# A change to a kernel

A Trainium2 kernel in raw Bass. Each change is traced through the code before it is run; then its result is given, and at the end why.

## The inputs

From the reference program:

~~~python
D_MODEL = 1024
BATCH = 1
SEQ = 512
DEPTH = 2
N_MIXERS = 2
N_A_LAYERS = (DEPTH + 1) // 2
N_B_LAYERS = DEPTH // 2
CONV_KERNEL = 31
POOL_WINDOWS = (2, 4, 8, 16)
N_POOL_GROUPS = len(POOL_WINDOWS)
POOL_GROUP_DIM = D_MODEL // N_POOL_GROUPS
D_FF = ((8 * D_MODEL // 3 + 127) // 128) * 128
FFN_CONV_KERNEL = 3
RMS_EPS = 1e-6
LN_EPS = 1e-5
kernel_name = "hybrid_conformerconv_msnpool_convffn"
_drawn_inputs = setup_inputs
def setup_inputs(seed: int = 0) -> dict:
    key = jax.random.key(seed)
    ks = jax.random.split(key, 24)
    f32 = jnp.float32
    D, G, Cg = D_MODEL, N_POOL_GROUPS, POOL_GROUP_DIM
    nrm = lambda k, shape, sc: jax.random.normal(k, shape, f32) * sc
    gain = lambda k, shape: 1.0 + 0.05 * jax.random.normal(k, shape, f32)
    return {
        "x": jax.random.normal(ks[0], (BATCH, SEQ, D), f32),
        "norm_mix": gain(ks[1], (DEPTH, D)),
        "norm_ffn": gain(ks[2], (DEPTH, D)),
        "conv_w_pw1": nrm(ks[3], (N_A_LAYERS, D, 2 * D), D ** -0.5),
        "conv_b_pw1": nrm(ks[4], (N_A_LAYERS, 2 * D), 0.02),
        "conv_w_dw": nrm(ks[5], (N_A_LAYERS, CONV_KERNEL, D), CONV_KERNEL ** -0.5),
        "conv_b_dw": nrm(ks[6], (N_A_LAYERS, D), 0.02),
        "conv_ln_g": gain(ks[7], (N_A_LAYERS, D)),
        "conv_ln_b": nrm(ks[8], (N_A_LAYERS, D), 0.02),
        "conv_w_pw2": nrm(ks[9], (N_A_LAYERS, D, D), D ** -0.5),
        "conv_b_pw2": nrm(ks[10], (N_A_LAYERS, D), 0.02),
        "pool_w": nrm(ks[11], (N_B_LAYERS, G, Cg, Cg), Cg ** -0.5),
        "pool_b": nrm(ks[12], (N_B_LAYERS, D), 0.02),
        "pool_scale": gain(ks[13], (N_B_LAYERS, D)),
        "ffn_w_up": nrm(ks[14], (DEPTH, D, 2 * D_FF), D ** -0.5),
        "ffn_w_dw": nrm(ks[15], (DEPTH, FFN_CONV_KERNEL, D_FF), FFN_CONV_KERNEL ** -0.5),
        "ffn_b_dw": nrm(ks[16], (DEPTH, D_FF), 0.02),
        "ffn_w_down": nrm(ks[17], (DEPTH, D_FF, D), D_FF ** -0.5),
        "final_norm": gain(ks[18], (D,)),
    }
def setup_inputs(seed=0):
    import zlib
    import numpy as np
    out = dict(_drawn_inputs(seed))
    spreads = {}
    factors = {'conv_b_pw1': 4.253,
     'conv_ln_b': 5.035,
     'conv_b_pw2': 3.193,
     'pool_b': 4.289,
     'ffn_b_dw': 4.644}
    for name, (base, spread) in spreads.items():
        noise = np.random.default_rng([zlib.crc32(name.encode()), seed]).standard_normal(out[name].shape)
        drawn = base * np.exp(spread * noise) if base else spread * noise
        out[name] = __import__('jax').numpy.asarray(drawn.astype(out[name].dtype))
    for name, factor in factors.items():
        out[name] = (out[name] * factor).astype(out[name].dtype)
    return out
~~~

## The kernel

This version passes the check below. Parts that the changes do not touch are left out, as marked.

~~~python
import concourse.bass as bass
from concourse import mybir
from contextlib import ExitStack
P = 128
D = 1024
T = 512
FF = 2816
KD = D // P
KF = FF // P
UNIT = 8 * 2 * P
HALF = UNIT // 2
DOWN_K = KF // 2
DOWN_UNIT = DOWN_K * P
POOL_UNIT = 2 * 2 * 2 * P
TAPS = 31
PAD = TAPS - 1
WINDOWS = (2, 4, 8, 16)
GROUP = D // len(WINDOWS)
BLOCKS = T // P
HT = T // 2
BAND = 3 * P
START = 16
BAND_COLS = len(WINDOWS) * (BAND + START)
RMS_EPS = 1e-6
# ... lines 25 to 35 stand in the diff
M_UP[1] = M_POOL + 1
M_DOWN[1] = M_UP[1] + UP_STEPS
DRAINED_PW1, DRAINED_UP = 0, (PW1_STEPS, PW1_STEPS + UP_STEPS)
X_PW2, X_DOWN, X_POOL = 0, (KD, 3 * KD), 2 * KD
H_IN, H_PW2, H_DOWN, H_POOL = 0, KD, 2 * KD, 3 * KD
Q_IN, Q_PW2, Q_DOWN, Q_POOL = 0, KD, (2 * KD, 4 * KD), 3 * KD
S_IN, S_PW2, S_DOWN, S_POOL = 0, KD + 1, (2 * (KD + 1), 4 * (KD + 1)), 3 * (KD + 1)
# ... lines 43 to 65 stand in the diff
    ctx = ExitStack()
    with ctx:
        at = [nc.sbuf_base]
        def place(name, shape, dt, offset=None):
            size = 4
            for n in shape[1:]:
                size *= n
            size = (size + 31) // 32 * 32
            if offset is None:
                offset = at[0]
                at[0] += size
            return nc.alloc_sbuf_tensor_at(name, shape, dt, offset=offset)
        at[0] = (at[0] + 31) // 32 * 32
        par = place("par", [P, N_COLS], f32)
        ident = place("ident", [P, P], f32)
        ones = place("ones", [P, P], f32)
        mean_w = place("mean_w", [P, P], f32)
# ... lines 83 to 91 left out
        U_HI = at[0]
# ... lines 93 to 95 left out
        H_HI = at[0]
        h_hi = place("h_hi", [P, KD, T], f32r)
        H_LO = at[0]
        h_lo = place("h_lo", [P, KD, T], f32r)
        w_raw = [place(f"w_raw{s}", [P, UNIT], f32) for s in range(2)]
        w_hi = [place(f"w_hi{s}", [P, UNIT], f32r) for s in range(2)]
        w_lo = [place(f"w_lo{s}", [P, UNIT], f32r) for s in range(2)]
        rms = place("rms", [P, T], f32)
        sumsq = place("sumsq", [P, T], f32)
        sq = place("sq", [P, 2, T], f32)
        ACT_IN = at[0]
        act_in = place("act_in", [P, 2, 2 + T], f32)
        y = place("y", [P, 2, T], f32)
# ... lines 109 to 129 stand in the diff
        band = place("band", [P, BAND_COLS], f32r, ACT_IN)
        map_hi = place("map_hi", [P, BLOCKS, D], f32r, U_HI)
        map_lo = place("map_lo", [P, BLOCKS, D], f32r, U_HI + BLOCKS * D * 4)
        pool_sq = place("pool_sq", [P, KD, T], f32, U_HI + 2 * BLOCKS * D * 4)
        out_sb = place("out_sb", [P, KD, T], f32, U_HI)
        bank = [ctx.enter_context(nc.psum_tensor(f"bank{b}", [P, T], f32)) for b in range(8)]
        def sem(name):
            return ctx.enter_context(nc.semaphore(name))
        def sems(name, n=2):
# ... lines 139 to 148 stand in the diff
        stat_mm, root_done, rms_ready = sem("stat_mm"), sem("root_done"), sem("rms_ready")
        tok_root, tok_factor = sem("tok_root"), sem("tok_factor")
# ... lines 151 to 162 stand in the diff
        tap2_done, tap1_done, conv3_done = sems("tap2_done"), sems("tap1_done"), sems("conv3_done")
        silu_done, act_scaled = sems("silu_done"), sems("act_scaled")
        u_rounded, u_split = sems("u_rounded"), sems("u_split")
        band_loaded, band_rounded, pool_vecs = sem("band_loaded"), sem("band_rounded"), sem("pool_vecs")
        shifted = sem("shifted")
        map_mm, map_rounded, map_split = sem("map_mm"), sem("map_rounded"), sem("map_split")
        window_mm, start_scaled, start_added = sem("window_mm"), sem("start_scaled"), sem("start_added")
        half_mm, half_updated, half_squared = sem("half_mm"), sem("half_updated"), sem("half_squared")
        half_stat, half_root, half_factor, half_spread = sem("half_stat"), sem("half_root"), sem("half_factor"), sem("half_spread")
        out_ready = sem("out_ready")
        def col(name, i, n=1):
            return par[:, bass.ds(COL[name] + i, n)]
        def flat(ap):
            return ap.rearrange("p a t -> p (a t)")
        def chunk(tensor, c):
# ... lines 178 to 183 stand in the diff
        @block.sync
        def _(sp):
            sp.dma_start(par[:, :], vecs).then_inc(par_loaded, 16)
            sp.dma_start(x_res[:, 0:2, :], x_in[:, 0:2, :]).then_inc(x_loaded[0], 16)
            def load_step(source, first, m, columns):
                for s in range(2):
                    sp.wait_ge(w_split[s], m)
                    sp.dma_start(w_raw[s][:, 0:columns], source[first + s]).then_inc(raw_loaded[s], 16)
            sp.dma_start(w_raw[0][:, 0:HALF], w_pw1[0][:, 0:HALF]).then_inc(half_loaded, 16)
            sp.dma_start(w_raw[0][:, HALF:UNIT], w_pw1[0][:, HALF:UNIT]).then_inc(raw_loaded[0], 16)
            for q in range(1, 4):
# ... lines 195 to 202 stand in the diff
                if layer == 1:
                    for t in range(2):
                        sp.wait_ge(u_split[t], UP_STEPS)
                    sp.dma_start(band_raw[:, :], band_in).then_inc(band_loaded, 16)
                    load_step(w_pool, 0, M_POOL, POOL_UNIT)
                with sp.Fori(0, UP_STEPS) as i:
                    load_step(w_up, 2 * i + 2 * UP_STEPS * layer, M_UP[layer] + i, UNIT)
                with sp.Fori(0, DOWN_STEPS) as e:
                    load_step(w_down, 2 * e + 2 * DOWN_STEPS * layer, M_DOWN[layer] + e, DOWN_UNIT)
            for h in range(2):
                for c in range(KD):
                    sp.wait_ge(out_ready, KD * h + c + 1)
                    sp.dma_start(out[:, c, h * HT:(h + 1) * HT], out_sb[:, c, h * HT:(h + 1) * HT]).then_inc(out_stored, 16)
            sp.wait_ge(out_stored, 16 * 2 * KD)
        @block.gpsimd
        def _(pool):
            nc.gpsimd.memset(ones[:, :], 1.0).then_inc(consts_set, 1)
            nc.gpsimd.memset(mean_w[:, :], 1.0 / D).then_inc(consts_set, 1)
            nc.gpsimd.memset(eps[:, 0:1], RMS_EPS).then_inc(consts_set, 1)
# ... lines 222 to 233 stand in the diff
                act.wait_ge(raw_loaded[s], 16 * (m + 1))
                act.wait_ge(unit_done[s], m)
                nc.scalar.activation(w_hi[s][:, 0:columns], w_raw[s][:, 0:columns], ACT.Copy).then_inc(w_rounded[s], 1)
            def round_x(c, norm, s_index, t):
                act.wait_ge(summed, s_index)
                nc.scalar.activation(sq[:, t, :], chunk(x_res, c), ACT.Square).then_inc(squared, 1)
                if norm is not None:
                    nc.scalar.activation(chunk(h_hi, c), chunk(x_res, c), ACT.Copy, scale=col(norm, c)).then_inc(h_rounded, 1)
# ... lines 242 to 248 left out
            for c in range(KD):
                act.wait_ge(x_loaded[c // 2], 16)
                nc.scalar.activation(h_hi[:, c, :], x_res[:, c, :], ACT.Copy, scale=col("mix0", c)).then_inc(h_rounded, 1)
                if c == 1:
                    act.wait_ge(half_loaded, 16)
                    nc.scalar.activation(w_hi[0][:, 0:HALF], w_raw[0][:, 0:HALF], ACT.Copy).then_inc(half_rounded, 1)
                    act.wait_ge(raw_loaded[0], 16)
                    nc.scalar.activation(w_hi[0][:, HALF:UNIT], w_raw[0][:, HALF:UNIT], ACT.Copy).then_inc(w_rounded[0], 1)
                if c >= 2:
                    square_in(c - 2)
            act.wait_ge(raw_loaded[1], 16)
# ... lines 260 to 266 stand in the diff
                nc.scalar.activation(warm[:, :], eps[:, 0:1], ACT.Sqrt)
            def root_by_token(n, offset):
                nc.scalar.activation(root_tok[:, :], bank[BANK_SUM][:, 0:BLOCKS], ACT.Sqrt, scale=1.0 / D, bias=eps[:, offset:offset + 1]).then_inc(tok_root, 1)
# ... lines 270 to 306 stand in the diff
                nc.scalar.activation(dev_sq[:, c, :], conv_out[:, c, :], ACT.Square).then_inc(dev_squared, 1)
            act.wait_ge(dev_summed, 1)
            root_by_token(0, 1)
            nc.scalar.activation(warm[:, :], eps[:, 0:1], ACT.Silu)
            for c in range(KD):
                act.wait_ge(normed, c + 1)
                nc.scalar.activation(conv_out[:, c, :], conv_out[:, c, :], ACT.Silu, scale=col("ln_g", c), bias=col("ln_b", c)).then_inc(swished, 1)
# ... lines 314 to 324 left out
            def up_step(layer, i, columns, first=False):
# ... lines 326 to 329 left out
                for t in range(2):
                    act.wait_ge(drained[t], f + i + 1)
                    w = COL["ffn_dw"] + 4 * (layer * KF + t) + 8 * i
                    nc.scalar.activation(y[:, t, :], act_in[:, t, 2:2 + T], ACT.Identity,
                                         scale=par[:, bass.ds(w + 2, 1)], bias=par[:, bass.ds(w + 3, 1)]).then_inc(tap2_done[t], 1)
# ... lines 335 to 397 left out
        def _(dve):
            V = nc.vector
            def split_unit(s, m, columns):
                dve.wait_ge(w_rounded[s], m + 1)
                V.tensor_tensor(w_lo[s][:, 0:columns], w_raw[s][:, 0:columns], as_f32(w_hi[s][:, 0:columns]), SUB).then_inc(w_split[s], 1)
# ... lines 403 to 417 left out
            for c in range(KD):
                dve.wait_ge(x_loaded[c // 2], 16)
                dve.wait_ge(h_rounded, H_IN + c + 1)
                V.scalar_tensor_tensor(h_lo[:, c, :], x_res[:, c, :], col("mix0", c), as_f32(h_hi[:, c, :]), MUL, SUB).then_inc(h_split, 1)
                if c == 1:
                    dve.wait_ge(half_rounded, 1)
                    V.tensor_tensor(w_lo[0][:, 0:HALF], w_raw[0][:, 0:HALF], as_f32(w_hi[0][:, 0:HALF]), SUB).then_inc(half_split, 1)
                    dve.wait_ge(w_rounded[0], 1)
                    V.tensor_tensor(w_lo[0][:, HALF:UNIT], w_raw[0][:, HALF:UNIT], as_f32(w_hi[0][:, HALF:UNIT]), SUB).then_inc(w_split[0], 1)
            split_unit(1, M_PW1, UNIT)
            for c in range(KD):
# ... lines 429 to 437 stand in the diff
                V.reciprocal(root_tok[:, :], root_tok[:, :]).then_inc(tok_factor, 1)
            dve.wait_ge(consts_set, CONSTS)
            dve.wait_ge(ident_loaded, 16)
# ... lines 441 to 497 stand in the diff
            clear_sums()
            spread_factors(0)
            dve.wait_ge(spread_mm, 1)
            def split_v(c):
                dve.wait_ge(v_rounded, c + 1)
                V.tensor_tensor(v_lo[:, c, :], conv_out[:, c, :], as_f32(v_hi[:, c, :]), SUB).then_inc(v_split, 1)
            for c in range(KD):
                V.tensor_tensor(conv_out[:, c, :], conv_out[:, c, :], bank[BANK_SUM][:, :], MUL).then_inc(normed, 1)
# ... lines 506 to 514 left out
                        V.scalar_tensor_tensor(x_res[:, c, :], bank[2 * s + t][:, :], col("b_pw2", c), x_res[:, c, :], ADD, ADD).then_inc(x_updated, 1)
# ... lines 516 to 557 left out
            for layer in range(DEPTH):
                if layer == 1:
# ... lines 560 to 574 left out
                    for c in range(KD):
                        w = WINDOWS[c // 2]
                        src, gain = bank[BANKS_WINDOW[c]], pool_gain[:, c:c + 1]
# ... lines 578 to 619 left out
        def _(pe):
            M = nc.tensor
            def three_passes(dst, s, w_at, hi, lo, start, stop):
                a, b = w_hi[s][:, w_at:w_at + P], w_lo[s][:, w_at:w_at + P]
                M.matmul(dst, a, hi, start=start, stop=False)
                M.matmul(dst, a, lo, start=False, stop=False)
                return M.matmul(dst, b, hi, start=False, stop=stop)
            def unit(s, m, hi, lo, before=None, whole=True):
                if whole:
                    pe.wait_ge(w_split[s], m + 1)
                for k in range(KD):
                    if before:
                        before(k)
                    for t in range(2):
                        last = three_passes(bank[2 * s + t][:, :], s, (2 * k + t) * P, hi[:, k, :], lo[:, k, :], k == 0, k == KD - 1)
                last.then_inc(unit_done[s], 1)
            def wait_drained(banks, count):
                for b in banks:
                    pe.wait_ge(drained[b], count)
            def sum_channels(n):
                pe.wait_ge(summed, (KD + 1) * (n + 1))
                M.matmul(bank[BANK_SUM][:, :], ones[:, :], sumsq[:, :], start=True, stop=True).then_inc(stat_mm, 1)
            def h_chunks(first, at_once):
                def before(k):
                    if k == 0 or k >= at_once:
                        pe.wait_ge(h_split, first + max(k + 1, at_once))
                return before
            def v_chunks(first):
# ... lines 648 to 676 stand in the diff
                return last
            def spread_blocks(dst, factors, blocks):
                for j in blocks:
                    last = M.matmul(dst[:, j * P:(j + 1) * P], factors[:, j:j + 1].broadcast_to([P, P]), ident[:, :], start=True, stop=True, skip_group_check=True)
                return last
            def spread(n):
                pe.wait_ge(tok_factor, n + 1)
                spread_blocks(bank[BANK_SUM], root_tok, range(BLOCKS)).then_inc(spread_mm, 1)
# ... lines 685 to 687 left out
            def first_chunks(k):
# ... lines 689 to 691 left out
                if k == KD // 2:
                    pe.wait_ge(w_split[0], M_PW1 + 1)
            def first_norm(k):
                if k == 4:
                    sum_channels(0)
            def second_norm(k):
                if k == 5:
                    pe.wait_ge(summed, (KD + 1) * 4)
# ... lines 700 to 711 stand in the diff
            for i in range(PW1_STEPS):
                for s in range(2):
# ... lines 714 to 725 stand in the diff
                sum_by_token(dev_sq[:, 2 * pair, :], start=pair == 0, stop=False)
            for c in (KD - 2, KD - 1):
                pe.wait_ge(dev_squared, c + 1)
                last = sum_by_token(dev_sq[:, c, :], start=False, stop=c == KD - 1)
            last.then_inc(dev_summed, 1)
# ... lines 731 to 744 left out
            def stat_half(h):
                dst = bank[BANKS_LAST[h][1]]
                pe.wait_ge(half_squared, h + 1)
                for b in range(2):
                    at_block = slice((2 * h + b) * P, (2 * h + b + 1) * P)
                    M.matmul(dst[:, b:b + 1], sumsq[:, at_block], ones[:, 0:1], start=b == 0, stop=False, skip_group_check=True)
                    last = M.matmul(dst[:, b:b + 1], sq[:, 1, at_block], ones[:, 0:1], start=False, stop=True, skip_group_check=True)
# ... lines 752 to 755 left out
            def last_half(h):
                dst, at_half = bank[BANKS_LAST[h][0]][:, h * HT:(h + 1) * HT], slice(h * HT, (h + 1) * HT)
                if h == 0:
                    pe.wait_ge(x_updated, X_DOWN[1] + KD - 2)
                for s in range(2):
                    pe.wait_ge(w_split[s], M_DOWN[1] + KD)
                    for k in range(DOWN_K):
                        kk = s * DOWN_K + k
                        last = three_passes(dst, s, k * P, u_hi[:, kk, at_half], u_lo[:, kk, at_half], kk == 0, kk == KF - 1)
# ... lines 765 to 770 left out
            def down_step(layer, j, tiles=2):
                for t in range(tiles):
# ... lines 773 to 775 left out
                    for s in range(2):
# ... lines 777 to 779 left out
                        for k in range(DOWN_K):
                            kk = s * DOWN_K + k
                            last = three_passes(bank[t][:, :], s, k * P, u_hi[:, kk, :], u_lo[:, kk, :], kk == 0, kk == KF - 1)
                        last.then_inc(unit_done[s], 1)
            for layer in range(DEPTH):
                if layer == 1:
                    for group in range(len(WINDOWS)):
                        slot = group // 2
# ... lines 788 to 793 left out
                        for j in range(BLOCKS):
                            for k in range(2):
                                c, at_w = 2 * group + k, ((group % 2) * 2 + k) * GROUP
                                tok_hi, tok_lo = h_hi[:, c, j * P:(j + 1) * P], h_lo[:, c, j * P:(j + 1) * P]
                                hi, lo = w_hi[slot][:, at_w:at_w + GROUP], w_lo[slot][:, at_w:at_w + GROUP]
                                first = M.matmul(map_bank(group, j), tok_hi, hi, start=k == 0, stop=False)
# ... lines 800 to 802 left out
                                last = M.matmul(map_bank(group, j), tok_lo, hi, start=False, stop=k == 1)
# ... lines 804 to 808 left out
                    for c in range(KD):
                        group, dst = c // 2, bank[BANKS_WINDOW[c]]
# ... lines 811 to 816 left out
                        parts = [m[:, j, c * P:(c + 1) * P] for j in range(BLOCKS) for m in (map_hi, map_lo)]
# ... lines 818 to 824 left out
                        for n in range(2):
                            last = M.matmul(dst[:, 0:START], parts[n], band[:, at_start:at_start + START], start=False, stop=n == 1, skip_group_check=True)
# ... lines 827 to 842 left out
def _columns(v):
    return v.reshape(-1, P).T
def _bands():
    import numpy as np
    token, position = np.arange(P)[:, None], np.arange(2 * P)[None, :]
    bands = [np.concatenate([np.zeros((P, P)), ((position >= token) & (position < token + w)) - w * (position == token)], axis=1) for w in WINDOWS]
    starts = [(position == token)[:, :START] * np.maximum(w - 1 - token, 0) for w in WINDOWS]
    return np.concatenate(bands + starts, axis=1).astype(np.float32)
def kernel(**inputs):
    import numpy as np
# ... lines 853 to 864 stand in the diff
    up = a["ffn_w_up"].reshape(DEPTH, KD, P, 2, UP_STEPS, 2 * P).transpose(0, 4, 3, 2, 1, 5).reshape(DEPTH * 2 * UP_STEPS, P, UNIT)
    down = a["ffn_w_down"].reshape(DEPTH, 2, DOWN_K, P, DOWN_STEPS, P).transpose(0, 4, 1, 3, 2, 5).reshape(DEPTH * 2 * DOWN_STEPS, P, DOWN_UNIT)
    pool = a["pool_w"][0].reshape(2, 2, 2, P, 2 * P).transpose(0, 3, 1, 2, 4).reshape(2, P, POOL_UNIT)
    arrays = {
        "x": a["x"][0].reshape(T, KD, P).transpose(2, 1, 0),
# ... lines 870 to 876 stand in the diff
    args = [nc.dram_tensor(k, v.shape, mybir.dt.float32, kind="ExternalInput").ap() for k, v in arrays.items()]
    out = nc.dram_tensor("out", (P, KD, T), mybir.dt.float32, kind="ExternalOutput").ap()
    build(nc, *args, out)
    r = run_bass_kernel_spmd(nc, [arrays], core_ids=[0])
    return np.ascontiguousarray(r.results[0]["out"].transpose(2, 1, 0).reshape(1, T, D))
~~~

## The check

Each version is built for the chip and then run in the instruction-level simulator with its race detector on. The run must end, and the outputs must be finite and agree with the reference within bounds. A version can fail by a data race, a semaphore race, a deadlock, NaN or inf, wrong values, a read of memory that it has not written, or a refusal by the build. The simulator fills memory that was never written with NaN and refuses most reads of bytes that still belong to an earlier tile.

## Change 1, to the kernel above

~~~diff
--- before.py
+++ after.py
@@ -25,11 +25,13 @@
 LN_EPS = 1e-5
 DEPTH = 2
 PW1_STEPS = 4
+CONV_UNITS = 8
 PW2_STEPS = 2
 UP_STEPS = KF // 2
 DOWN_STEPS = KD
 M_PW1 = 0
-M_PW2 = M_PW1 + PW1_STEPS
+M_CONV = M_PW1 + PW1_STEPS
+M_PW2 = M_CONV + CONV_UNITS // 4
 M_UP = [M_PW2 + PW2_STEPS, 0]
 M_DOWN = [M_UP[0] + UP_STEPS, 0]
 M_POOL = M_DOWN[0] + DOWN_STEPS
@@ -43,23 +45,23 @@
 COL = {}
 _at = 0
 for _name, _n in [("mix0", KD), ("mix1", KD), ("ffn0", KD), ("ffn1", KD), ("final", KD), ("b_pw1", 2 * KD),
-                  ("b_dw", KD), ("ln_g", KD), ("ln_b", KD), ("b_pw2", KD), ("pool_b", KD), ("pool_s", KD),
-                  ("w_dw", KD * TAPS), ("ffn_dw", DEPTH * KF * 4)]:
+                  ("b_dw", KD // 2), ("b_conv", CONV_UNITS), ("ln_g", KD), ("ln_b", KD), ("b_pw2", KD), ("pool_b", KD), ("pool_s", KD),
+                  ("w_dw", KD // 2 * TAPS), ("ffn_dw", DEPTH * KF * 4)]:
     COL[_name] = _at
     _at += _n
 N_COLS = _at
-PE_TAPS = [12, 12, 12, 15]
-DIAG_TAPS = [12, 12]
-EXTRA_TAPS = PE_TAPS[3] - DIAG_TAPS[1]
-SPLIT_TAPS = 26
-EARLY_TAPS = 22
+SHIFTS = (TAPS + 1) // 2
+HALF_CH = P // 2
+EVEN = (PAD + T) // 2
+EVEN_PITCH = EVEN + 1
+CONV_SLOT = (2, 0, 1, 3)
 BANK_SUM, BANK_MEAN = 4, 7
 BANK_IDLE = 3
 BANKS_LAST = [(1, 4, 5), (2, 6, 7)]
-BANKS_CONV = [(5, 6), (5, 6), (5, 6), (0, 1)]
+BANKS_ACC, BANKS_VAL = (4, 5), (6, 7)
 BANKS_MAP = [(2, 3), (5, 6), (7, 0), (2, 3)]
 BANKS_WINDOW = (4, 1, 5, 6, 7, 4, 5, 6)
-def build(nc, x_in, vecs, ident_in, band_in, w_pw1, w_pw2, w_up, w_down, w_pool, out):
+def build(nc, x_in, vecs, ident_in, band_in, w_pw1, w_conv, w_pw2, w_up, w_down, w_pool, out):
     f32, f32r = mybir.dt.float32, mybir.dt.float32r
     ALU, ACT = mybir.AluOpType, mybir.ActivationFunctionType
     MUL, ADD, SUB = ALU.mult, ALU.add, ALU.subtract
@@ -109,21 +111,16 @@
         v_hi, v_lo = u_lo[:, 0:KD, :], u_lo[:, KD:2 * KD, :]
         conv_out = place("conv_out", [P, KD, T], f32, U_HI)
         o = U_HI + KD * T * 4
-        glu = place("glu", [P, 2, PAD + T], f32, o)
-        glu_hi = place("glu_hi", [P, 4, PAD + T], f32r, o + 4352)
-        glu_lo = place("glu_lo", [P, 4, PAD + T], f32r, o + 4352 + 8704)
-        val, gate = y, act_in[:, :, 2:2 + T]
-        o_taps = o + 5 * 4352
-        tap_hi = place("tap_hi", [P, KD * TAPS], f32r, o_taps)
-        tap_lo = place("tap_lo", [P, KD * TAPS], f32r, o_taps + 1024)
-        o_diag = [o_taps + 2048, o_taps + 2048 + 4 * DIAG_TAPS[0] * P * 4]
-        diag_hi = [[place(f"diag_hi{q}{t}", [P, DIAG_TAPS[q], P], f32r, o_diag[q] + t * DIAG_TAPS[q] * P * 4)
-                    for t in range(2)] for q in range(2)]
-        diag_lo = [[place(f"diag_lo{q}{t}", [P, DIAG_TAPS[q], P], f32r, o_diag[q] + (2 + t) * DIAG_TAPS[q] * P * 4)
-                    for t in range(2)] for q in range(2)]
-        assert o_diag[1] + 4 * DIAG_TAPS[1] * P * 4 <= U_HI + 2 * KF * T * 4
-        extra_hi, extra_lo = [[place(f"extra_{part}{t}", [P, EXTRA_TAPS, P], f32r, H_LO + (2 * n + t) * EXTRA_TAPS * P * 4)
-                               for t in range(2)] for n, part in enumerate(("hi", "lo"))]
+        glu = place("glu", [P, 4, PAD + T + 2], f32, o)
+        glu_last = place("glu_last", [P, 2, PAD + T + 2], f32, o + 8704)
+        even_hi = place("even_hi", [P, 12, EVEN_PITCH], f32r, o + 13056)
+        even_lo = place("even_lo", [P, 12, EVEN_PITCH], f32r, o + 2 * 13056)
+        gate = act_in[:, :, 2:2 + T]
+        o += 3 * 13056
+        w_raw += [place("w_raw2", [P, UNIT], f32, o), place("w_raw3", [P, UNIT], f32, H_LO)]
+        w_hi += [place("w_hi2", [P, UNIT], f32r, o + 8192), place("w_hi3", [P, UNIT], f32r, H_HI)]
+        w_lo += [place("w_lo2", [P, UNIT], f32r, o + 16384), place("w_lo3", [P, UNIT], f32r, H_HI + 8192)]
+        assert o + 24576 <= U_HI + 2 * KF * T * 4
         dev_sq = place("dev_sq", [P, KD, T], f32, H_HI)
         in_sq = place("in_sq", [P, KD, T], f32, U_HI)
         band_raw = place("band_raw", [P, BAND_COLS], f32, ACT_IN)
@@ -139,10 +136,10 @@
             return [sem(f"{name}{i}") for i in range(n)]
         par_loaded, ident_loaded, out_stored = sem("par_loaded"), sem("ident_loaded"), sem("out_stored")
         x_loaded = sems("x_loaded", 4)
-        raw_loaded = sems("raw_loaded")
-        w_rounded = sems("w_rounded")
-        w_split = sems("w_split")
-        unit_done = sems("unit_done")
+        raw_loaded = sems("raw_loaded", 4)
+        w_rounded = sems("w_rounded", 4)
+        w_split = sems("w_split", 4)
+        unit_done = sems("unit_done", 4)
         drained = sems("drained", 4)
         x_updated, h_rounded, h_split = sem("x_updated"), sem("h_rounded"), sem("h_split")
         squared, summed = sem("squared"), sem("summed")
@@ -151,12 +148,9 @@
         spread_mm, spread_read = sem("spread_mm"), sem("spread_read")
         half_loaded, half_rounded, half_split = sem("half_loaded"), sem("half_rounded"), sem("half_split")
         consts_set, memory_cleared = sem("consts_set"), sem("memory_cleared")
-        taps_split, tap_rounded = sem("taps_split"), sem("tap_rounded")
-        diag_ready = sems("diag_ready")
         gate_ready, glu_done = sems("gate_ready"), sems("glu_done")
-        glu_rounded, glu_split = sems("glu_rounded"), sems("glu_split")
-        tap_step = sems("tap_step")
-        conv_mm, conv_drained = sems("conv_mm"), sem("conv_drained")
+        even_rounded, even_split, even_crossed = sem("even_rounded"), sem("even_split"), sem("even_crossed")
+        tap_step, even_drained = sems("tap_step"), sem("even_drained")
         mean_mm, centred = sem("mean_mm"), sem("centred")
         dev_squared, dev_paired, dev_summed = sem("dev_squared"), sem("dev_paired"), sem("dev_summed")
         normed, swished, v_rounded, v_split = sem("normed"), sem("swished"), sem("v_rounded"), sem("v_split")
@@ -178,6 +172,8 @@
             return flat(tensor[:, bass.ds(c, 1), :])
         def as_f32(ap):
             return ap.bitcast(f32)
+        def by_parity(ap):
+            return ap[:, 0:2 * EVEN].rearrange("p (j q) -> p q j", q=2)
         def map_bank(group, j):
             return bank[BANKS_MAP[group][j // 2]][:, (j % 2) * GROUP:(j % 2 + 1) * GROUP]
         block = ctx.enter_context(nc.Block())
@@ -195,8 +191,23 @@
                 sp.dma_start(x_res[:, 2 * q:2 * q + 2, :], x_in[:, 2 * q:2 * q + 2, :]).then_inc(x_loaded[q], 16)
             sp.dma_start(w_raw[1][:, :], w_pw1[1]).then_inc(raw_loaded[1], 16)
             sp.dma_start(ident[:, :], ident_in).then_inc(ident_loaded, 16)
-            with sp.Fori(1, PW1_STEPS) as i:
-                load_step(w_pw1, 2 * i, M_PW1 + i, UNIT)
+            def load_conv(u):
+                s, m = CONV_SLOT[u % 4], u // 4 + (0 if CONV_SLOT[u % 4] >= 2 else M_CONV)
+                if m:
+                    sp.wait_ge(w_split[s], m)
+                sp.dma_start(w_raw[s][:, :], w_conv[u]).then_inc(raw_loaded[s], 16)
+            load_step(w_pw1, 2, M_PW1 + 1, UNIT)
+            load_conv(0)
+            load_step(w_pw1, 4, M_PW1 + 2, UNIT)
+            load_conv(4)
+            load_step(w_pw1, 6, M_PW1 + 3, UNIT)
+            load_conv(1)
+            load_conv(2)
+            load_conv(5)
+            sp.wait_ge(unit_done[1], M_PW1 + PW1_STEPS)
+            load_conv(3)
+            load_conv(6)
+            load_conv(7)
             with sp.Fori(0, PW2_STEPS) as i:
                 load_step(w_pw2, 2 * i, M_PW2 + i, UNIT)
             for layer in range(DEPTH):
@@ -222,12 +233,45 @@
             nc.gpsimd.memset(eps[:, 1:2], LN_EPS).then_inc(consts_set, 1)
             nc.gpsimd.memset(act_in[:, :, 0:2], 0.0).then_inc(consts_set, 1)
             nc.gpsimd.memset(glu[:, :, 0:PAD], 0.0).then_inc(consts_set, 1)
+            nc.gpsimd.memset(glu_last[:, :, 0:PAD], 0.0).then_inc(consts_set, 1)
             for t in range(max(WINDOWS) - 1):
                 nc.gpsimd.memset(inv_count[:, t:t + 1], 1.0 / (t + 1)).then_inc(consts_set, 1)
+            def split(s, m):
+                pool.wait_ge(w_rounded[s], m + 1)
+                nc.gpsimd.tensor_tensor(w_lo[s][:, :], w_raw[s][:, :], as_f32(w_hi[s][:, :]), SUB).then_inc(w_split[s], 1)
+            def split_even(n, s, m):
+                pool.wait_ge(w_split[s], m)
+                pool.wait_ge(even_rounded, 4 * n + 4)
+                for half in range(2):
+                    if n or half:
+                        pool.wait_ge(even_split, 2 * n + half)
+                    ch, at_even = slice(half * HALF_CH, (half + 1) * HALF_CH), slice(3 * n + half, 3 * n + half + 2)
+                    nc.gpsimd.tensor_tensor(even_lo[ch, at_even, 0:EVEN], by_parity(glu_last[ch, n % 2, :]), as_f32(even_hi[ch, at_even, 0:EVEN]), SUB).then_inc(even_split, 1)
+            for m in (M_PW1 + 1, M_PW1 + 2, M_PW1 + 3):
+                for s in range(2):
+                    split(s, m)
+                    if (m, s) == (M_PW1 + 1, 1):
+                        split(CONV_SLOT[0], 0)
+            split_even(0, 1, M_PW1 + PW1_STEPS)
+            split_even(1, 1, M_PW1 + PW1_STEPS)
+            pool.wait_ge(even_split, 4)
+            split(CONV_SLOT[1], M_CONV)
+            split(CONV_SLOT[2], M_CONV)
+            split(CONV_SLOT[3], 0)
+            split_even(2, CONV_SLOT[3], 1)
+            pool.wait_ge(even_split, 6)
+            split(CONV_SLOT[0], 1)
+            split_even(3, CONV_SLOT[0], 2)
+            pool.wait_ge(even_split, 8)
+            split(CONV_SLOT[1], M_CONV + 1)
+            split(CONV_SLOT[2], M_CONV + 1)
+            split(CONV_SLOT[3], 1)
+            for s in range(2):
+                split(s, M_PW2)
             for pair in range(PW1_STEPS - 1):
                 pool.wait_ge(dev_squared, 2 * pair + 2)
                 nc.gpsimd.tensor_tensor(dev_sq[:, 2 * pair, :], dev_sq[:, 2 * pair, :], dev_sq[:, 2 * pair + 1, :], ADD).then_inc(dev_paired, 1)
-        CONSTS = 6 + max(WINDOWS) - 1
+        CONSTS = 7 + max(WINDOWS) - 1
         @block.scalar
         def _(act):
             def round_unit(s, m, columns):
@@ -260,7 +304,6 @@
             nc.scalar.activation(w_hi[1][:, :], w_raw[1][:, :], ACT.Copy).then_inc(w_rounded[1], 1)
             square_in(KD - 2)
             square_in(KD - 1)
-            nc.scalar.activation(tap_hi[:, :], par[:, COL["w_dw"]:COL["w_dw"] + KD * TAPS], ACT.Copy).then_inc(tap_rounded, 1)
             round_unit(0, M_PW1 + 1, UNIT)
             root(0)
             def touch_root():
@@ -270,37 +313,67 @@
             def read_spread(n, dst):
                 act.wait_ge(spread_mm, n + 1)
                 nc.scalar.activation(dst[:, :], bank[BANK_SUM][:, :], ACT.Copy).then_inc(spread_read, 1)
-            def diagonals(i, t):
-                if i == 0 and t == 0:
-                    act.wait_ge(ident_loaded, 16)
-                    act.wait_ge(taps_split, 1)
-                if i >= 2:
-                    act.wait_ge(conv_mm[t], i - 1)
-                for k in range(DIAG_TAPS[i % 2]):
-                    w = (2 * i + t) * TAPS + k
-                    nc.scalar.activation(diag_hi[i % 2][t][:, k, :], ident[:, :], ACT.Copy, scale=as_f32(tap_hi[:, w:w + 1])).then_inc(diag_ready[t], 1)
-                    nc.scalar.activation(diag_lo[i % 2][t][:, k, :], ident[:, :], ACT.Copy, scale=as_f32(tap_lo[:, w:w + 1])).then_inc(diag_ready[t], 1)
-            for i in range(PW1_STEPS):
+            def sigmoid(i):
                 for t in range(2):
                     act.wait_ge(drained[2 + t], DRAINED_PW1 + i + 1)
                     nc.scalar.activation(gate[:, t, :], gate[:, t, :], ACT.Sigmoid, bias=col("b_pw1", KD + 2 * i + t)).then_inc(gate_ready[t], 1)
-                if i:
-                    round_unit(0, M_PW1 + i + 1, UNIT)
-                round_unit(1, M_PW1 + i + 1, UNIT)
-                if i == PW1_STEPS - 1:
-                    for t in range(2):
-                        for k in range(EXTRA_TAPS):
-                            w = (2 * i + t) * TAPS + DIAG_TAPS[i % 2] + k
-                            nc.scalar.activation(extra_hi[t][:, k, :], ident[:, :], ACT.Copy, scale=as_f32(tap_hi[:, w:w + 1])).then_inc(diag_ready[t], 1)
-                            nc.scalar.activation(extra_lo[t][:, k, :], ident[:, :], ACT.Copy, scale=as_f32(tap_lo[:, w:w + 1])).then_inc(diag_ready[t], 1)
-                for t in range(2):
-                    act.wait_ge(glu_done[t], i + 1)
-                    if i >= 2:
-                        act.wait_ge(conv_mm[t], i - 1)
-                    nc.scalar.activation(glu_hi[:, 2 * (i % 2) + t, :], glu[:, t, :], ACT.Copy).then_inc(glu_rounded[t], 1)
-                for pair in ((0,), (1, 2), (3,), ())[i]:
-                    for t in range(2):
-                        diagonals(pair, t)
+            def round_even(n):
+                act.wait_ge(glu_done[n % 2], 3 + n // 2)
+                for half in range(2):
+                    ch, other = slice(half * HALF_CH, (half + 1) * HALF_CH), slice((1 - half) * HALF_CH, (2 - half) * HALF_CH)
+                    parts = by_parity(glu_last[ch, n % 2, :])
+                    nc.scalar.activation(even_hi[ch, 3 * n + half:3 * n + half + 2, 0:EVEN], parts, ACT.Copy).then_inc(even_rounded, 1)
+                    nc.scalar.activation(even_hi[other, 3 * n + 2 * half, 0:EVEN], parts[:, 1 - half, :], ACT.Copy).then_inc(even_rounded, 1)
+            def cross_even(n):
+                act.wait_ge(even_split, 2 * n + 2)
+                for half in range(2):
+                    ch, other = slice(half * HALF_CH, (half + 1) * HALF_CH), slice((1 - half) * HALF_CH, (2 - half) * HALF_CH)
+                    nc.scalar.activation(even_lo[other, 3 * n + 2 * half, 0:EVEN], as_f32(even_lo[ch, 3 * n + 1, 0:EVEN]), ACT.Copy).then_inc(even_crossed, 1)
+            def drain_conv(u):
+                n, g, s = u // 2, u % 2, CONV_SLOT[u % 4]
+                act.wait_ge(unit_done[s], u // 4 + 1 + (0 if s >= 2 else M_CONV))
+                for p in range(2):
+                    rows = slice(p * HALF_CH, (p + 1) * HALF_CH)
+                    bias = par[rows, COL["b_conv"] + u:COL["b_conv"] + u + 1]
+                    nc.scalar.activation(conv_out[g * HALF_CH:(g + 1) * HALF_CH, KD // 2 + n, p:T:2], bank[u % 4][rows, 0:T // 2], ACT.Identity, bias=bias).then_inc(even_drained, 1)
+            def round_first(s):
+                act.wait_ge(raw_loaded[s], 16)
+                nc.scalar.activation(w_hi[s][:, :], w_raw[s][:, :], ACT.Copy).then_inc(w_rounded[s], 1)
+            sigmoid(0)
+            round_unit(1, M_PW1 + 1, UNIT)
+            round_first(CONV_SLOT[0])
+            round_unit(0, M_PW1 + 2, UNIT)
+            round_unit(1, M_PW1 + 2, UNIT)
+            sigmoid(1)
+            round_unit(0, M_PW1 + 3, UNIT)
+            round_unit(1, M_PW1 + 3, UNIT)
+            sigmoid(2)
+            round_even(0)
+            round_even(1)
+            round_unit(CONV_SLOT[1], M_CONV, UNIT)
+            cross_even(0)
+            cross_even(1)
+            round_unit(CONV_SLOT[2], M_CONV, UNIT)
+            sigmoid(3)
+            round_first(CONV_SLOT[3])
+            round_unit(CONV_SLOT[0], 1, UNIT)
+            drain_conv(0)
+            round_even(2)
+            round_even(3)
+            drain_conv(1)
+            round_unit(CONV_SLOT[1], M_CONV + 1, UNIT)
+            cross_even(2)
+            drain_conv(2)
+            round_unit(CONV_SLOT[2], M_CONV + 1, UNIT)
+            cross_even(3)
+            drain_conv(3)
+            round_unit(CONV_SLOT[3], 1, UNIT)
+            drain_conv(4)
+            drain_conv(5)
+            round_unit(0, M_PW2, UNIT)
+            drain_conv(6)
+            round_unit(1, M_PW2, UNIT)
+            drain_conv(7)
             touch_root()
             for c in range(KD):
                 act.wait_ge(centred, c + 1)
@@ -429,9 +502,6 @@
                 dve.wait_ge(squared, Q_IN + c + 1)
                 dve.wait_ge(summed, S_IN + c + 1)
                 V.tensor_tensor(sumsq[:, :], sumsq[:, :], in_sq[:, c, :], ADD).then_inc(summed, 1)
-            dve.wait_ge(tap_rounded, 1)
-            V.tensor_tensor(tap_lo[:, :], par[:, COL["w_dw"]:COL["w_dw"] + KD * TAPS], as_f32(tap_hi[:, :]), SUB).then_inc(taps_split, 1)
-            split_unit(0, M_PW1 + 1, UNIT)
             inverse(0)
             def spread_factors(n):
                 dve.wait_ge(tok_root, n + 1)
@@ -441,57 +511,58 @@
             V.tensor_tensor(pool_shift[:, :], col("pool_b", 0, KD), col("pool_s", 0, KD), MUL).then_inc(pool_vecs, 1)
             for group, w in enumerate(WINDOWS):
                 V.tensor_scalar(pool_gain[:, 2 * group:2 * group + 2], col("pool_s", 2 * group, 2), 1.0 / w, None, MUL).then_inc(pool_vecs, 1)
-            steps_before = [sum(TAPS - n for n in PE_TAPS[:i]) for i in range(PW1_STEPS)]
             def taps(i, first=0, last=TAPS):
-                for k in range(max(first, PE_TAPS[i]), last):
+                for k in range(first, last):
                     for t in range(2):
-                        c = 2 * i + t
-                        src, w = glu[:, t, k:k + T], col("w_dw", c * TAPS + k)
-                        if k == PE_TAPS[i]:
-                            V.tensor_scalar(conv_out[:, c, :], src, w, col("b_dw", c), MUL, ADD).then_inc(tap_step[t], 1)
+                        c, acc = 2 * i + t, bank[BANKS_ACC[t]][:, :]
+                        src, w = glu[:, c, k:k + T], col("w_dw", c * TAPS + k)
+                        if k:
+                            dve.wait_ge(tap_step[t], TAPS * i + k)
+                            V.scalar_tensor_tensor(acc if k < TAPS - 1 else conv_out[:, c, :], src, w, acc, MUL, ADD).then_inc(tap_step[t], 1)
                         else:
-                            dve.wait_ge(tap_step[t], steps_before[i] + k - PE_TAPS[i])
-                            V.scalar_tensor_tensor(conv_out[:, c, :], src, w, conv_out[:, c, :], MUL, ADD).then_inc(tap_step[t], 1)
-            def conv_sum(i):
-                for t in range(2):
-                    dve.wait_ge(tap_step[t], steps_before[i] + TAPS - PE_TAPS[i])
-                    dve.wait_ge(conv_mm[t], i + 1)
-                    V.tensor_tensor(conv_out[:, 2 * i + t, :], bank[BANKS_CONV[i][t]][:, :], conv_out[:, 2 * i + t, :], ADD).then_inc(conv_drained, 1)
-            def drain_pair(i):
-                for b, dst in ((2, gate), (0, val)) if i else ((0, val), (2, gate)):
-                    for t in range(2):
-                        dve.wait_ge(unit_done[b // 2], M_PW1 + i + 1)
-                        V.tensor_tensor(dst[:, t, :], bank[b + t][:, :], rms[:, :], MUL).then_inc(drained[b + t], 1)
-            for i in range(PW1_STEPS):
-                if i == 1:
-                    taps(0, last=EARLY_TAPS)
-                    drain_pair(1)
-                    taps(0, first=EARLY_TAPS, last=SPLIT_TAPS)
-                    for s in range(2):
-                        split_unit(s, M_PW1 + 2, UNIT)
-                    taps(0, first=SPLIT_TAPS)
-                elif i:
-                    taps(i - 1, last=EARLY_TAPS)
-                    conv_sum(i - 2)
-                    taps(i - 1, first=EARLY_TAPS)
-                if i != 1:
-                    drain_pair(i)
+                            dve.wait_ge(glu_done[t], i + 1)
+                            if i:
+                                dve.wait_ge(tap_step[t], TAPS * i)
+                            V.tensor_scalar(acc, src, w, col("b_dw", c), MUL, ADD).then_inc(tap_step[t], 1)
+            def drain_val(i):
+                for t in range(2):
+                    dve.wait_ge(unit_done[0], M_PW1 + i + 1)
+                    V.tensor_tensor(bank[BANKS_VAL[t]][:, :], bank[t][:, :], rms[:, :], MUL).then_inc(drained[t], 1)
+            def drain_gate(i):
+                for t in range(2):
+                    dve.wait_ge(unit_done[1], M_PW1 + i + 1)
+                    V.tensor_tensor(gate[:, t, :], bank[2 + t][:, :], rms[:, :], MUL).then_inc(drained[2 + t], 1)
+            def multiply(i):
                 for t in range(2):
                     dve.wait_ge(gate_ready[t], i + 1)
                     dve.wait_ge(drained[t], DRAINED_PW1 + i + 1)
-                    if i:
-                        dve.wait_ge(tap_step[t], steps_before[i - 1] + TAPS - PE_TAPS[i - 1])
-                    V.scalar_tensor_tensor(glu[:, t, PAD:PAD + T], val[:, t, :], col("b_pw1", 2 * i + t), gate[:, t, :], ADD, MUL).then_inc(glu_done[t], 1)
-                for s in ((1,), (), (0, 1), (0, 1))[i]:
-                    split_unit(s, M_PW1 + i + 1, UNIT)
-                for t in range(2):
-                    dve.wait_ge(glu_rounded[t], i + 1)
-                    slot = 2 * (i % 2) + t
-                    V.tensor_tensor(glu_lo[:, slot, :], glu[:, t, :], as_f32(glu_hi[:, slot, :]), SUB).then_inc(glu_split[t], 1)
-            taps(PW1_STEPS - 1, last=EARLY_TAPS)
-            conv_sum(PW1_STEPS - 2)
-            taps(PW1_STEPS - 1, first=EARLY_TAPS)
-            conv_sum(PW1_STEPS - 1)
+                    if i == PW1_STEPS - 1:
+                        dve.wait_ge(even_rounded, 4 * (t + 1))
+                        dve.wait_ge(even_split, 2 * (t + 1))
+                    dst = glu[:, 2 * i + t, PAD:PAD + T] if i < 2 else glu_last[:, t, PAD:PAD + T]
+                    V.scalar_tensor_tensor(dst, bank[BANKS_VAL[t]][:, :], col("b_pw1", 2 * i + t), gate[:, t, :], ADD, MUL).then_inc(glu_done[t], 1)
+            drain_val(0)
+            drain_gate(0)
+            multiply(0)
+            taps(0, 0, 8)
+            drain_val(1)
+            taps(0, 8, 13)
+            drain_gate(1)
+            taps(0, 13, 15)
+            multiply(1)
+            taps(0, 15, 20)
+            drain_val(2)
+            taps(0, 20, 25)
+            drain_gate(2)
+            taps(0, 25, 27)
+            multiply(2)
+            taps(0, 27)
+            drain_val(3)
+            taps(1, 0, 6)
+            drain_gate(3)
+            taps(1, 6, 8)
+            multiply(3)
+            taps(1, 8)
             dve.wait_ge(mean_mm, 1)
             for c in range(KD):
                 V.tensor_tensor(conv_out[:, c, :], conv_out[:, c, :], bank[BANK_MEAN][:, :], SUB).then_inc(centred, 1)
@@ -648,29 +719,22 @@
                 def before(k):
                     pe.wait_ge(v_split, first + k + 1)
                 return before
-            def tensor_taps(i):
-                n = PE_TAPS[i]
-                for t in range(2):
-                    pe.wait_ge(diag_ready[t], 2 * (sum(PE_TAPS[:i]) + DIAG_TAPS[i % 2]))
-                    pe.wait_ge(glu_split[t], i + 1)
-                    if 1 <= i < PW1_STEPS - 1:
-                        pe.wait_ge(conv_drained, 2 * (i - 1) + t + 1)
-                    for k in range(n):
-                        slot, dst = 2 * (i % 2) + t, bank[BANKS_CONV[i][t]][:, :]
-                        hi, lo = glu_hi[:, slot, k:k + T], glu_lo[:, slot, k:k + T]
-                        at_extra = k - DIAG_TAPS[i % 2]
-                        if at_extra == 0:
-                            pe.wait_ge(diag_ready[t], 2 * sum(PE_TAPS[:i + 1]))
-                        if at_extra < 0:
-                            tap, rest = diag_hi[i % 2][t][:, k, :], diag_lo[i % 2][t][:, k, :]
-                        else:
-                            tap, rest = extra_hi[t][:, at_extra, :], extra_lo[t][:, at_extra, :]
-                        M.matmul(dst, tap, hi, start=k == 0, stop=False)
-                        M.matmul(dst, tap, lo, start=False, stop=False)
-                        last = M.matmul(dst, rest, hi, start=False, stop=k == n - 1)
-                    last.then_inc(conv_mm[t], 1)
-                    if i == PW1_STEPS - 1 and t == 0:
-                        sum_for_mean(PW1_STEPS - 2)
+            def conv_unit(u):
+                n, g, s = u // 2, u % 2, CONV_SLOT[u % 4]
+                pe.wait_ge(even_rounded, 4 * n + 4)
+                pe.wait_ge(even_crossed, 2 * n + 2)
+                pe.wait_ge(w_split[s], u // 4 + 1 + (0 if s >= 2 else M_CONV))
+                if u >= 4:
+                    pe.wait_ge(even_drained, 2 * (u - 4) + 2)
+                elif u == 0:
+                    wait_drained((0, 1), DRAINED_PW1 + PW1_STEPS)
+                elif u == 2:
+                    wait_drained((2, 3), DRAINED_PW1 + PW1_STEPS)
+                dst = bank[u % 4][:, 0:T // 2]
+                for k in range(SHIFTS):
+                    hi, lo = (x[:, 3 * n + 2 * g, k:k + T // 2] for x in (even_hi, even_lo))
+                    last = three_passes(dst, s, k * P, hi, lo, k == 0, k == SHIFTS - 1)
+                last.then_inc(unit_done[s], 1)
             def sum_by_token(src, start, stop):
                 for j in range(BLOCKS):
                     last = M.matmul(bank[BANK_SUM][:, j:j + 1], src[:, j * P:(j + 1) * P], ones[:, 0:1], start=start and j == 0, stop=stop, skip_group_check=True)
@@ -700,12 +764,12 @@
                     sum_by_token(sumsq[:, :], start=True, stop=True).then_inc(stat_mm, 1)
                 if k == 7:
                     spread(1)
-            def sum_for_mean(i):
-                for c in (2 * i, 2 * i + 1):
-                    pe.wait_ge(conv_drained, c + 1)
-                    last = M.matmul(bank[BANK_MEAN][:, :], mean_w[:, :], conv_out[:, c, :], start=c == 0, stop=c == KD - 1)
-                if i == PW1_STEPS - 1:
-                    last.then_inc(mean_mm, 1)
+            def sum_for_mean(c, start=False, stop=False):
+                if c < KD // 2:
+                    pe.wait_ge(tap_step[c % 2], TAPS * (c // 2 + 1))
+                else:
+                    pe.wait_ge(even_drained, 4 * (c - KD // 2) + 4)
+                return M.matmul(bank[BANK_MEAN][:, :], mean_w[:, :], conv_out[:, c, :], start=start, stop=stop)
             pe.wait_ge(consts_set, CONSTS)
             pe.wait_ge(x_loaded[0], 16)
             keep_busy(13)
@@ -714,12 +778,18 @@
                     if i:
                         wait_drained((2 * s, 2 * s + 1), DRAINED_PW1 + i)
                     unit(s, M_PW1 + i, h_hi, h_lo, (first_chunks, first_norm)[s] if i == 0 else None, whole=i > 0 or s > 0)
-                if i >= 2:
-                    sum_for_mean(i - 2)
-                if i:
-                    tensor_taps(i - 1)
-            tensor_taps(PW1_STEPS - 1)
-            sum_for_mean(PW1_STEPS - 1)
+            for n in range(KD // 2):
+                conv_unit(2 * n)
+                conv_unit(2 * n + 1)
+                if n == 0:
+                    for t in range(2):
+                        pe.wait_ge(glu_done[t], PW1_STEPS)
+                        sum_for_mean(t, start=t == 0)
+                else:
+                    sum_for_mean(KD // 2 + n - 1)
+            sum_for_mean(2)
+            sum_for_mean(3)
+            sum_for_mean(KD - 1, stop=True).then_inc(mean_mm, 1)
             keep_busy(8)
             for pair in range(PW1_STEPS - 1):
                 pe.wait_ge(dev_paired, pair + 1)
@@ -853,12 +923,24 @@
     import concourse.bacc as bacc
     from concourse.bass_utils import run_bass_kernel_spmd
     a = {k: np.asarray(v) for k, v in inputs.items()}
-    w_dw = a["conv_w_dw"][0].reshape(TAPS, KD, P).transpose(2, 1, 0).reshape(P, KD * TAPS)
+    dw = a["conv_w_dw"][0].reshape(TAPS, KD, 2, HALF_CH)
+    w_dw = dw[:, :KD // 2].reshape(TAPS, KD // 2, P).transpose(2, 1, 0).reshape(P, KD // 2 * TAPS)
+    w_conv = np.zeros((CONV_UNITS, 2, HALF_CH, SHIFTS, 2, HALF_CH), np.float32)
+    ch = np.arange(HALF_CH)
+    for u in range(CONV_UNITS):
+        for k in range(SHIFTS):
+            for q in range(2):
+                for p in range(2):
+                    if 0 <= 2 * k + q - p < TAPS:
+                        w_conv[u, q, ch, k, p, ch] = dw[2 * k + q - p, KD // 2 + u // 2, u % 2]
+    b_conv = a["conv_b_dw"][0][D // 2:].reshape(CONV_UNITS, HALF_CH)
+    b_conv = np.concatenate([b_conv, b_conv], axis=1).T
     ffn_dw = np.concatenate([a["ffn_w_dw"], a["ffn_b_dw"][:, None, :]], axis=1)
     ffn_dw = ffn_dw.reshape(DEPTH, 4, KF, P).transpose(3, 0, 2, 1).reshape(P, DEPTH * KF * 4)
     vecs = np.concatenate(
         [_columns(v) for v in (a["norm_mix"][0], a["norm_mix"][1], a["norm_ffn"][0], a["norm_ffn"][1], a["final_norm"],
-                               a["conv_b_pw1"][0], a["conv_b_dw"][0], a["conv_ln_g"][0], a["conv_ln_b"][0],
+                               a["conv_b_pw1"][0], a["conv_b_dw"][0][:D // 2])] + [b_conv] +
+        [_columns(v) for v in (a["conv_ln_g"][0], a["conv_ln_b"][0],
                                a["conv_b_pw2"][0], a["pool_b"][0], a["pool_scale"][0])] + [w_dw, ffn_dw], axis=1)
     pw1 = a["conv_w_pw1"][0].reshape(KD, P, 2, PW1_STEPS, 2 * P).transpose(3, 2, 1, 0, 4).reshape(2 * PW1_STEPS, P, UNIT)
     pw2 = a["conv_w_pw2"][0].reshape(KD, P, 2 * PW2_STEPS, 2 * P).transpose(2, 1, 0, 3).reshape(2 * PW2_STEPS, P, UNIT)
@@ -870,7 +952,7 @@
         "vecs": vecs,
         "ident": np.eye(P, dtype=np.float32),
         "band": _bands(),
-        "w_pw1": pw1, "w_pw2": pw2, "w_up": up, "w_down": down, "w_pool": pool,
+        "w_pw1": pw1, "w_conv": w_conv.reshape(CONV_UNITS, P, UNIT), "w_pw2": pw2, "w_up": up, "w_down": down, "w_pool": pool,
     }
     arrays = {k: np.ascontiguousarray(v) for k, v in arrays.items()}
     nc = bacc.Bacc("TRN2", target_bir_lowering=False, num_devices=1)
~~~

### Trace

1. Inventory by hunk.
   - Constants: CONV_UNITS, M_CONV=4, M_PW2=6. Column table: half `b_dw`, new `b_conv`, half `w_dw`. BANKS_ACC=(4,5) and BANKS_VAL=(6,7), with BANK_SUM=4 and BANK_MEAN=7 kept.
   - SBUF: `glu`, `glu_last`, `even_hi`, `even_lo`, and weight slots 2 and 3 replace the diagonals.
   - Semaphores: four weight slots, the `even_*` family, `even_drained`; `by_parity` is added.
   - SP: explicit pw1 and conv loads.
   - GpSimd: unit splits and `split_even`.
   - ACT: `sigmoid`, `round_even`, `cross_even`, `drain_conv`.
   - DVE: taps accumulate in PSUM; val is drained into banks 6 and 7.
   - PE: `conv_unit`, and `sum_for_mean` per chunk, into bank 7.
   - Host: `w_conv`, `b_conv`, `vecs`.

2. Space. The base o is U_HI+16384. `glu` takes 4*544*4=8704 and `glu_last` 4352, so `even_hi` starts at o+13056. Each even buffer is 12*272*4=13056. Slot 2 starts at U_HI+55552 and ends at U_HI+80128, under 90112. `w_raw3` covers the first 8192 bytes of H_LO; `w_hi3` and `w_lo3` fill the 16384 of H_HI. Is h still being read by then? `sp.wait_ge(unit_done[1], M_PW1 + PW1_STEPS)` stands before `load_conv(3)`, and the rounding of slot 3 waits for that load. The aliases are ordered.

3. Unwritten bytes. `by_parity` reads columns 0..541: PAD by the memset, 30..541 by `multiply`. Columns 542 and 543 stay unread. `conv_unit` reads k:k+256 with k up to 15, ending at 271=EVEN, all written.

4. Loads. Slot 0 has m=0..3, conv units 1 and 5 at m=4 and 5, then pw2 at 6. `load_conv(5)` waits w_split[0]>=5. Slot 2: unit 0 without a wait, unit 4 waits w_split[2]>=1. Slot 3: unit 3, then unit 7 waits w_split[3]>=1. Rounding waits 16*(m+1) and unit_done>=m, which also covers the overwrite of `w_lo` by the GpSimd split, since that waits w_rounded. Increments of w_split[0] move from DVE (m=0) to GpSimd (m=1), ordered through SP's wait and the load. No semaphore race appears.

5. Layout of the even slots for n. Low half writes 3n (parity 0) and 3n+1 (parity 1); high half writes 3n+1 (parity 0) and 3n+2 (parity 1). The crossing copies put parity 1 of low channels in the high rows of 3n and parity 0 of high channels in the low rows of 3n+2. `conv_unit` reads 3n+2g, with q=0 low and q=1 high, matching `w_conv`. Output token 2j+p uses padded index 2(j+k)+q, tap 2k+q-p. `drain_conv` writes p:T:2 from rows p. The arithmetic agrees.

6. Is a cycle possible? ACT reaches `drain_conv(0)` after `round_unit(2,1)`, which needs unit_done[2]>=1 from conv_unit(0). That needs even_crossed>=2 (earlier on ACT), w_split[2]>=1, and drained[0], drained[1]>=4 from `drain_val(3)`. DVE `multiply(3)` needs even_split>=4, given by GpSimd after even_rounded>=8, which ACT issues before `sigmoid(3)`. conv_unit(4) needs even_crossed>=6; ACT's `cross_even(2)` follows `round_unit(0, 5)`, needing unit_done[0]>=5 from conv_unit(1). Units 4 to 7 need even_drained>=2,4,6,8, all reachable. No cycle is found.

7. Operands. `V.scalar_tensor_tensor(acc..., src, w, acc` has one PSUM tensor input, and `drain_val` has one PSUM input with fp32 output to PSUM; both legal. GpSimd touches only SBUF. The 64-row starts are quadrant starts.

8. Bank 4. Its old user is the first norm: `sum_channels(0)` and the root. DVE's first tap comes after `inverse(0)`, which follows the root. The next writer is `sum_by_token` on dev_sq, after all taps through mean_mm and centred. Ordered.

9. Bank 7. It is both `BANKS_VAL[1]` and BANK_MEAN. Writers and readers on DVE: `drain_val(i)` with t=1 writes it, `multiply(i)` with t=1 reads it through `bank[BANKS_VAL[t]][:, :]`. Last read: multiply(3), t=1, which increments glu_done[1] to 4. Multiply(3), t=0 reads bank 6 and increments glu_done[0] to 4. What holds PE from bank 7 until then?

10. The PE lines for n==0 are
    `for t in range(2):`
    `pe.wait_ge(glu_done[t], PW1_STEPS)`
    `sum_for_mean(t, start=t == 0)`.
    Trip t=0 waits glu_done[0]>=4 only, then tap_step[0]>=31, then issues a matmul with start into the whole of bank 7. The glu_done[1] wait comes in trip t=1, after that matmul. So the first mean matmul follows only multiply(3), t=0.

11. Could another wait cover it? tap_step[0]>=31 is reached by `taps(0, 27)`, before `drain_val(3)`. conv_unit(0) waits drained[0], drained[1]>=4, which orders the val writes but not the later read. Its even_rounded>=4 and even_crossed>=2 come from chunks of step 2. conv_unit(1) adds even_rounded>=4, even_crossed>=2 and w_split[0]>=5; that split is released by even_split>=4 and by the ACT rounding at M_CONV, which stands before `sigmoid(3)`. None depends on glu_done[1]=4. DVE issues t=1 right after t=0, but nothing ties its completion to PE.

12. Consequence: the matmul writing bank 7 and the DVE read of the same bytes are unordered. The Trainium skill's PSUM page says that a TensorE write and a VectorE access on one bank and quadrant at once is a collision with an error and wrong data, not arbitration. Values could also be overwritten by the mean before `multiply(3)` uses them.

13. Remaining places. `keep_busy(8)` follows even_drained>=16 through `sum_for_mean(KD - 1, stop=True)`, so bank 3 is free if that is its target; its body is left out. Overwrite of `glu_last` at i=3 waits even_rounded>=4(t+1) and even_split>=2(t+1), closed. Mean order is 0,1,4,5,6,2,3,7, with one start and one stop.

14. Weighing: layout, weights, counts and space hold, and no deadlock appears. The single gap is the bank 7 hand-over: the t=0 mean matmul is ordered behind glu_done[0] but not behind the t=1 read. It is missing on every schedule as an ordering, even where timing would hide it. The forecast is a reported data race.

Verdict before the run: it fails with a data race (chance of passing: 14 in 100).

### Result

The version failed with a data race.

~~~text
PsumBankConflict: PSUM bank conflict (core 0): PE WRITE(bank7) and the earlier DVE READ(bank7) both use PSUM bank 7, partitions 0-31, and nothing orders them: the earlier instruction is DVE instruction #128 and engine PE is only synchronized with DVE instructions through #127.
Prior Instruction I-1400 : DVE TensorScalarPtr wait:S[even_split]>=4 out=[dt.float32@glu_last_79_set+574:[[1088, 128], [1, 512]]] in=[dt.float32@bank7_set:[[512, 128], [1, 512]], dt.float32@par_49_set+47:[[408, 128], [1, 1]], dt.float32@act_in_75_set+516:[[1028, 128], [1, 512]]] op0=AluOpType.add reverse0=False op1=AluOpType.mult reverse1=False apply_transpose=False is_tensor_scalar_addr=False is_scalar_tensor_tensor=True is_tensor_tensor_scan=False negate_second_output=False  update:S[glu_done1]++1
Current Instruction I-2781 :  PE Matmult wait:S[tap_step0]>=31 out=[dt.float32@bank7_set:[[512, 128], [1, 512]]] in=[dt.float32@conv_out_77_set:[[4096, 128], [1, 512]], dt.float32@mean_w_52_set:[[128, 128], [1, 128]]] start_tensor_calc=True stop_tensor_calc=False tile_size=(128, 128) tile_position=(0, 0) 
~~~

## Trying a fix

Step 10 found it. DVE #128, reading `bank7` with `par` column 47 = 40 + 7 and raising `glu_done1`, is `multiply(3)`, t=1. PE, waiting on `tap_step0`, is covered only through #127. Both `glu_done` waits must precede the first mean matmul.

~~~diff
--- before.py
+++ after.py
@@ -785,4 +785,5 @@
                     for t in range(2):
                         pe.wait_ge(glu_done[t], PW1_STEPS)
+                    for t in range(2):
                         sum_for_mean(t, start=t == 0)
                 else:
~~~

PE now sees `glu_done[1]` at 4 before it first writes bank 7, so both last reads are ordered ahead. No count changes, and `multiply(3)` needs only earlier PE units, so no cycle arises. Banks 0 to 6 show no second gap: `drained`, `even_drained` and `mean_mm` are among the waits that guard the printed hand-overs. The remaining risk is a fault that the first one hid, in left-out lines or in the values. Chance of passing: 85 in 100.

The patched version passed the check.

The run confirms that the hoisted wait closes the reported pair and that no second fault shows in the check; the patched version was not run on a chip. It cures the fault, since the awaited count is the increment of the t=1 read itself. The overlap that it rules out, of the t=0 mean matmul with that read, is the fault itself. Of the two waits only `glu_done[1]` is needed ahead of bank 7: `glu_done[0]` at 4 stands for the read of bank 6, which the mean does not write.

## Why change 1 failed

The rule is in the message and on the Trainium skill's PSUM page: a TensorE write and a VectorE access to one bank and quadrant must be ordered, and the hardware does not arbitrate. Before the change val was `y`, in SBUF, so the mean took over no bank from `multiply`.

On a chip nothing enforces the order either; an overlap would raise the collision error and spoil data, and an early write would replace val. Whether the timing makes them meet is not run.

The trace in hindsight. Steps 9 to 12 decided it, and they hold.

Step 11 is right that for n=0 even_rounded>=4 and even_crossed>=2 need nothing later than `multiply(2)`: `round_even(0)` waits for `glu_done[0]` at 3, and `cross_even(0)` stands on ACT behind `round_even(1)`, which waits for `glu_done[1]` at 3. The split behind w_split[0]>=5 also takes in `round_even(1)`, still one short of the 4 that was wanting.

The first result reports only this fault. The pass of the patched version supports the closings on aliases, counts, layout and deadlock in steps 2 to 8 and 13 as far as the simulator goes. The bank of `keep_busy` in step 13 and the end of the first norm in step 8 rested on left-out lines.

To carry over. When a PSUM bank passes from another engine's accesses to matmuls, check that the first matmul into it is ordered, directly or through a chain of waits, after the last of those accesses; a wait one trip later in the loop that issues the matmuls comes too late.
